# A change to a kernel

A Trainium2 kernel in Tile. Each change is traced through the code before it is run; then its result is given, and at the end why.

## The inputs

From the reference program:

~~~python
D_MODEL = 1024
BATCH = 1
SEQ = 1024
DEPTH = 1
GRID_W = 64
CTX_LEN = 256
D_POOL = 1024
POOL_GROUPS = 4
POOL_WINDOWS = (2, 4, 8, 16)
POOL_GW = D_POOL // POOL_GROUPS
D_LRU = 1024
LRU_BLOCKS = 8
LRU_BW = D_LRU // LRU_BLOCKS
LRU_CONV_W = 4
LRU_C = 8.0
D_FF = 3 * D_MODEL
FFN_CONV_W = 3
N_MOD = 6
EPS = 1e-6
D_IN = D_POOL + 2 * D_LRU + 2 * D_MODEL
SPLITS = (D_POOL, D_POOL + D_LRU, D_POOL + 2 * D_LRU, D_POOL + 2 * D_LRU + D_MODEL)
kernel_name = 'hybrid_pool_rglru_convffn_dit_block'
_drawn_inputs = setup_inputs
def setup_inputs(seed: int = 0) -> dict:
    key = jax.random.key(seed)
    ks = jax.random.split(key, 32)
    f32 = jnp.float32
    def nrm(k, shape, scale):
        return jax.random.normal(k, shape, f32) * scale
    p_lam = jax.random.uniform(ks[19], (DEPTH, 2, D_LRU), f32, 0.9, 0.999)
    return {
        'x': nrm(ks[0], (BATCH, SEQ, D_MODEL), 1.0),
        'c': nrm(ks[1], (BATCH, D_MODEL), 1.0),
        'ctx': nrm(ks[2], (BATCH, CTX_LEN, D_MODEL), 1.0),
        'c_ctx': nrm(ks[3], (D_MODEL,), 1.0),
        'w_mod': nrm(ks[4], (DEPTH, D_MODEL, N_MOD * D_MODEL), D_MODEL ** -0.5),
        'b_mod': nrm(ks[5], (DEPTH, N_MOD * D_MODEL), 0.01),
        'g_pre_mix': 1.0 + nrm(ks[6], (DEPTH, D_MODEL), 0.05),
        'g_post_mix': 1.0 + nrm(ks[7], (DEPTH, D_MODEL), 0.05),
        'g_pre_ffn': 1.0 + nrm(ks[8], (DEPTH, D_MODEL), 0.05),
        'g_post_ffn': 1.0 + nrm(ks[9], (DEPTH, D_MODEL), 0.05),
        'w_in': nrm(ks[10], (DEPTH, D_MODEL, D_IN), D_MODEL ** -0.5),
        'pool_w': nrm(ks[11], (DEPTH, POOL_GROUPS, POOL_GW, POOL_GW), POOL_GW ** -0.5),
        'pool_scale': 1.0 + nrm(ks[12], (DEPTH, D_POOL), 0.1),
        'lru_conv_w': nrm(ks[13], (DEPTH, LRU_CONV_W, D_LRU), LRU_CONV_W ** -0.5),
        'lru_conv_b': nrm(ks[14], (DEPTH, D_LRU), 0.01),
        'lru_wa': nrm(ks[15], (DEPTH, 2, LRU_BLOCKS, LRU_BW, LRU_BW), LRU_BW ** -0.5),
        'lru_ba': nrm(ks[16], (DEPTH, 2, D_LRU), 0.01),
        'lru_wx': nrm(ks[17], (DEPTH, 2, LRU_BLOCKS, LRU_BW, LRU_BW), LRU_BW ** -0.5),
        'lru_bx': nrm(ks[18], (DEPTH, 2, D_LRU), 0.01),
        'lru_lambda': jnp.log(p_lam) - jnp.log1p(-p_lam),
        'w_proj_pool': nrm(ks[20], (DEPTH, D_POOL, D_MODEL), D_POOL ** -0.5),
        'w_proj_lru': nrm(ks[21], (DEPTH, D_LRU, D_MODEL), D_LRU ** -0.5),
        'w_out': nrm(ks[22], (DEPTH, D_MODEL, D_MODEL), D_MODEL ** -0.5),
        'w_up': nrm(ks[23], (DEPTH, D_MODEL, 2 * D_FF), D_MODEL ** -0.5),
        'ffn_conv_w': nrm(ks[24], (DEPTH, FFN_CONV_W, FFN_CONV_W, 1, D_FF), 1.0 / FFN_CONV_W),
        'ffn_conv_b': nrm(ks[25], (DEPTH, D_FF), 0.01),
        'w_down': nrm(ks[26], (DEPTH, D_FF, D_MODEL), D_FF ** -0.5),
    }
def setup_inputs(seed=0):
    import zlib
    import numpy as np
    out = dict(_drawn_inputs(seed))
    spreads = {}
    factors = {'ctx': 22.851,
     'b_mod': 3.164,
     'lru_conv_b': 6.088,
     'lru_ba': 64.0,
     'lru_bx': 39.628,
     'ffn_conv_b': 8.0}
    for name, (base, spread) in spreads.items():
        noise = np.random.default_rng([zlib.crc32(name.encode()), seed]).standard_normal(out[name].shape)
        drawn = base * np.exp(spread * noise) if base else spread * noise
        out[name] = __import__('jax').numpy.asarray(drawn.astype(out[name].dtype))
    for name, factor in factors.items():
        out[name] = (out[name] * factor).astype(out[name].dtype)
    return out
~~~

## The kernel

This version passes the check below.

~~~python
from contextlib import ExitStack
import concourse.bass as bass
import concourse.tile as tile
from concourse import mybir
from concourse.masks import make_identity
from concourse._compat import with_exitstack
F32 = mybir.dt.float32
F32R = mybir.dt.float32r
AF = mybir.ActivationFunctionType
ALU = mybir.AluOpType
PSUM = bass.MemoryType.PSUM
D = 1024
SEQ = 1024
CTX = 256
P = 128
KT = 8
ROWS = 16
COLS = 64
NF = 24
NB = 8
WINDOWS = (2, 4, 8, 16)
EPS = 1e-6
SX = SEQ + CTX
_VEC_PARTS = [
    ("b_mod", 16), ("g_pre_mix", 8), ("pool_scale", 8), ("lru_conv_w", 32), ("lru_conv_b", 8),
    ("lru_ba", 16), ("lru_bx", 16), ("lam", 16), ("ffn_conv_w", 216), ("ffn_conv_b", 24), ("cc", 16),
]
VOFF = {}
_o = 0
for _n, _w in _VEC_PARTS:
    VOFF[_n] = _o
    _o += _w
NV = _o
@with_exitstack
def block_kernel(ctx: ExitStack, tc: tile.TileContext, x, cx, vecs, rowv, icnt, w_mod1, w_mod, w_in, pool_w,
                 lru_w, w_pp, w_pl, w_out, w_up, w_down, out):
    nc = tc.nc
    V, A, G, T = nc.vector, nc.scalar, nc.gpsimd, nc.tensor
    cpool = ctx.enter_context(tc.tile_pool(name="cpool", bufs=1))
    gpool = ctx.enter_context(tc.tile_pool(name="gpool", bufs=1))
    small = ctx.enter_context(tc.tile_pool(name="small", bufs=1))
    H = lambda name: gpool.tile([P, 2, KT, 2, 512], F32R, name=name, tag="H")
    vec = cpool.tile([P, NV], F32, name="vec")
    nc.sync.dma_start(vec, vecs)
    def vcol(name, i, n=1):
        return vec[:, VOFF[name] + i:VOFF[name] + i + n]
    ident = cpool.tile([P, P], F32, name="ident")
    make_identity(nc, ident)
    yl_d = tc.dram_tile([KT, P, 2, SEQ], F32, name="yl_d")
    yp_d = tc.dram_tile([KT, P, 2, SEQ], F32, name="yp_d")
    sg_d = tc.dram_tile([KT, P, 2, SEQ], F32, name="sg_d")
    gl_d = tc.dram_tile([KT, P, SEQ], F32, name="gl_d")
    m_d = tc.dram_tile([KT, P, 2, SEQ], F32, name="m_d")
    x1_d = tc.dram_tile([SEQ, D], F32, name="x1_d")
    row_d = tc.dram_tile([4, D], F32, name="row_d")
    nm = [0]
    def uid(s):
        nm[0] += 1
        return f"{s}{nm[0]}"
    def f32(ap):
        return ap.bitcast(F32)
    def split(hi, lo, src):
        A.copy(hi, src)
        V.tensor_sub(lo, src, f32(hi))
    def load_w(src, n=1024, tag="whl", bufs=3, pool=None, raw=None):
        if raw is None:
            raw = gpool.tile([P, n], F32, name=uid("raw"), tag="raw", bufs=3)
        nc.sync.dma_start(raw, src)
        w = (pool or gpool).tile([P, 2, n], F32R, name=uid("whl"), tag=tag, bufs=bufs)
        split(w[:, 0, :], w[:, 1, :], raw)
        return w
    def rstd_of(ss, n):
        nb = 3 if n == 1 else 1
        ms = small.tile([P, n], F32, name=uid("ms"), tag=f"ms{n}", bufs=nb)
        V.tensor_scalar(ms, ss, 1.0 / D, EPS, op0=ALU.mult, op1=ALU.add)
        y = small.tile([P, n], F32, name=uid("rs"), tag=f"rs{n}", bufs=nb)
        A.activation(y, ms, AF.Sqrt)
        V.reciprocal(y, y)
        q = small.tile([P, n], F32, name=uid("q"), tag=f"q{n}", bufs=nb)
        V.tensor_mul(q, y, y)
        V.tensor_mul(q, q, ms)
        V.tensor_scalar(q, q, -0.5, 1.5, op0=ALU.mult, op1=ALU.add)
        V.tensor_mul(y, y, q)
        return y
    cs = cpool.tile([P, KT, 2], F32, name="cs")
    ccv = vcol("cc", 0, 16).rearrange("p (k s) -> p k s", s=2)
    S1 = cpool.tile([P, KT, 2], F32, name="S1")
    B1 = cpool.tile([P, KT, 2], F32, name="B1")
    n4 = cpool.tile([P, 16], F32, name="n4")
    p4 = cpool.tile([P, 16], F32, name="p4")
    n8 = cpool.tile([P, 16], F32, name="n8")
    hba = vcol("lru_ba", 0, 32)
    def normed_rows(src, tok_tile, dst, junk, pt_tile, n_tok):
        tiles = []
        ss = small.tile([P, n_tok], F32, name=uid("ss"), tag=f"ss{n_tok}")
        for j in range(n_tok):
            xs = tok_tile()
            nc.sync.dma_start(xs, src[j * P:(j + 1) * P, :])
            A.activation(junk(), xs.rearrange("p (a b) -> p a b", b=512), AF.Square, accum_out=ss[:, j:j + 1])
            tiles.append(xs)
        r = rstd_of(ss, n_tok)
        for j, xs in enumerate(tiles):
            V.tensor_scalar(xs, xs, r[:, j:j + 1], None, op0=ALU.mult)
            for a in range(2):
                pt = pt_tile()
                for k in range(4):
                    T.transpose(pt[:, k, :], xs[:, (4 * a + k) * P:(4 * a + k + 1) * P], ident)
                cp = A.copy if a == 0 else V.tensor_copy
                cp(dst[:, 4 * a:4 * a + 4, j * P:(j + 1) * P], pt)
    def modulate(dst_hi, dst_lo, src, k, which):
        A.activation(dst_hi, src, AF.Identity, scale=S1[:, k, which:which + 1], bias=B1[:, k, which:which + 1])
        G.tensor_scalar(src, src, S1[:, k, which:which + 1], B1[:, k, which:which + 1],
                        op0=ALU.mult, op1=ALU.add)
        V.tensor_sub(dst_lo, src, f32(dst_hi))
    hx = H("hx")
    zctx = tc.tile_pool(name="zc", bufs=1, reuse_waits="tile")
    zc = zctx.__enter__()
    hc = [zc.tile([P, KT, CTX], F32R, name=f"hc{i}", tag=f"hc{i}") for i in range(2)]
    p1ctx = tc.tile_pool(name="z1p", bufs=3, space=PSUM, reuse_waits="tile")
    pp = p1ctx.__enter__()
    pt_tile = lambda: pp.tile([P, 4, P], F32, name=uid("pt"), tag="py", bufs=2)
    with tc.tile_pool(name="z0", bufs=1, reuse_waits="tile") as zp:
        sg = small.tile([P, 16], F32, name="sgc", tag="t16")
        A.activation(sg, vcol("cc", 0, 16), AF.Sigmoid)
        V.tensor_mul(cs, ccv, sg.rearrange("p (k s) -> p k s", s=2))
        csr = zp.tile([P, 2, KT, 2], F32R, name="csr", tag="csr")
        split(csr[:, 0], csr[:, 1], cs)
        xT = [zp.tile([P, KT, 512], F32, name=f"xT{h}", tag=f"xT{h}") for h in range(2)]
        w4 = lambda: zp.tile([P, 1024], F32, name=uid("w4"), tag="w4", bufs=7)
        junk = lambda: hx[:, 1, 0:2, 0, :]
        bm = vcol("b_mod", 0, 16)
        pre = []
        def mod_block(j):
            mt = pp.tile([P, 512], F32, name=uid("mt"), tag="py", bufs=2)
            for a in range(2):
                wm = w4()
                nc.sync.dma_start(wm, w_mod1[j, a])
                wmr = zp.tile([P, 2, 1024], F32R, name=uid("wmr"), tag="wmr", bufs=3)
                split(wmr[:, 0, :], wmr[:, 1, :], wm)
                for kk in range(4):
                    for i, (ci, wi) in enumerate(((0, 0), (0, 1), (1, 0))):
                        T.matmul(mt[0:2, 0:256], csr[:, ci, 4 * a + kk, :], wmr[:, wi, kk * 256:(kk + 1) * 256],
                                 start=(a == 0 and kk == 0 and i == 0), stop=(a == 1 and kk == 3 and i == 2))
            msb = zp.tile([2, 256], F32, name=uid("msb"), tag="msb", bufs=2)
            V.tensor_copy(msb, mt[0:2, 0:256])
            for a in range(2):
                T.transpose(mt[:, 256 + 2 * a:258 + 2 * a], msb[:, a * P:(a + 1) * P], ident[0:2, 0:2])
            V.tensor_scalar(B1[:, j, :], mt[:, 256:258], bm[:, j:j + 1], None, op0=ALU.add)
            V.tensor_scalar(S1[:, j, :], mt[:, 258:260], bm[:, 8 + j:9 + j], 1.0, op0=ALU.add, op1=ALU.add)
            V.tensor_scalar(S1[:, j, :], S1[:, j, :], vcol("g_pre_mix", j), None, op0=ALU.mult)
        def mod_x(h, k):
            modulate(hx[:, h, k, 0, :], hx[:, h, k, 1, :], xT[h][:, k, :], k, 0)
        X0, XJ, WJ = 2, 7, 2
        for j in range(KT):
            if j == X0:
                normed_rows(x[0:512, :], w4, xT[0], junk, pt_tile, 4)
                for k in range(j):
                    mod_x(0, k)
            if j == XJ:
                normed_rows(x[512:1024, :], w4, xT[1], junk, pt_tile, 4)
                for k in range(j):
                    mod_x(1, k)
            mod_block(j)
            if j >= X0:
                mod_x(0, j)
            if j >= XJ:
                mod_x(1, j)
            if j == WJ:
                pre = [load_w(w_in[u]) for u in (6, 7, 22)]
    def unit_mm(ps, w, act, n_act=2, extra=None, half_outer=False):
        wv = w.rearrange("p h (k c) -> p h k c", c=P)
        mm = None
        if half_outer:
            for h in range(n_act):
                for k in range(KT):
                    for i, (wi, ai) in enumerate(((0, 0), (0, 1), (1, 0))):
                        mm = T.matmul(ps[:, h * 512:(h + 1) * 512], wv[:, wi, k, :], act(h, k, ai),
                                      start=(k == 0 and i == 0), stop=(k == KT - 1 and i == 2))
            return mm
        for k in range(KT):
            for i, (wi, ai) in enumerate(((0, 0), (0, 1), (1, 0))):
                st, sp = (k == 0 and i == 0), (k == KT - 1 and i == 2)
                for h in range(n_act):
                    mm = T.matmul(ps[:, h * 512:(h + 1) * 512], wv[:, wi, k, :], act(h, k, ai), start=st, stop=sp)
                if extra is not None:
                    mm = T.matmul(extra[0], wv[:, wi, k, :], extra[1](k, ai), start=st, stop=sp)
        return mm
    hx_act = lambda h, k, i: hx[:, h, k, i, :]
    ones = cpool.tile([P, P], F32, name="ones")
    G.memset(ones, 1.0)
    def mod_steps(zp, pp, rng, nbuf):
        def row(i):
            t = gpool.tile([1, D], F32, name=uid("rowb"), tag="raw", bufs=3)
            nc.sync.dma_start(t, rowv[i:i + 1, :])
            return t
        for j in rng:
            acc = zp.tile([P, D], F32, name=uid("acc"), tag="acc", bufs=1)
            for k in range(KT):
                raw = gpool.tile([P, D], F32, name=uid("rawm"), tag="raw", bufs=3)
                nc.sync.dma_start(raw, w_mod[k * P:(k + 1) * P, j * D:(j + 1) * D])
                if k == 0:
                    V.tensor_scalar(acc, raw, cs[:, k, 0:1], None, op0=ALU.mult)
                else:
                    V.scalar_tensor_tensor(acc, raw, cs[:, k, 0:1], acc, op0=ALU.mult, op1=ALU.add)
                yield
            ps = pp.tile([P, SEQ], F32, name=uid("pm"), tag="pu", bufs=nbuf)
            for h in range(2):
                T.matmul(ps[:, h * 512:(h + 1) * 512], ones, acc[:, h * 512:(h + 1) * 512],
                         start=True, stop=True)
            o = acc[0:1, :]
            V.tensor_add(o, ps[0:1, :], row(j))
            if j == 0:
                V.tensor_mul(o, o, row(4))
            elif j == 2:
                V.scalar_tensor_tensor(o, o, 1.0, row(5), op0=ALU.add, op1=ALU.mult)
            elif j == 3:
                V.tensor_mul(o, o, row(6))
            G.dma_start(row_d[j:j + 1, :], o)
            yield
    def some(gen, n):
        for _ in range(n):
            next(gen, None)
    with tc.tile_pool(name="z1", bufs=1, reuse_waits="tile") as zp:
        n_unit = [0]
        mods = mod_steps(zp, pp, (0, 1), 3)
        wload = lambda u: pre.pop(0) if pre else load_w(w_in[u])
        def gate_unit(which, c):
            w = wload(24 + 8 * which + c)
            ps = pp.tile([P, SEQ], F32, name=uid("pg"), tag="pu")
            mm = unit_mm(ps, w, hx_act)
            s = zp.tile([P, SEQ], F32, name=uid("sg"), tag="sg", bufs=2)
            A.activation(s, ps, AF.Tanh, scale=0.5)
            G.dma_start(sg_d[c, :, which, :], s)
            return mm
        ds, pws, invs = {}, {}, {}
        def pool_unit(c):
            g = c // 2
            w = WINDOWS[g]
            wt = wload(c)
            ps = pp.tile([P, SEQ], F32, name=uid("pu"), tag="pu")
            n_unit[0] += 1
            mm = unit_mm(ps, wt, hx_act, half_outer=n_unit[0] <= NHO)
            pr = w // 2
            nr = ROWS + w - 1
            up = zp.tile([P, nr, COLS], F32, name=uid("up"), tag="up", bufs=2)
            G.memset(up[:, 0:pr, :], 0.0)
            if nr > pr + ROWS:
                G.memset(up[:, pr + ROWS:nr, :], 0.0)
            A.copy(up[:, pr:pr + ROWS, :], ps.rearrange("p (r w) -> p r w", w=COLS))
            if c % 2 == 0:
                inv = zp.tile([P, SEQ], F32, name=uid("inv"), tag="inv")
                nc.sync.dma_start(inv, icnt[g:g + 1, :].to_broadcast([P, SEQ]))
                praw = zp.tile([P, 512], F32, name=uid("praw"), tag="praw")
                nc.sync.dma_start(praw, pool_w[g])
                pw = zp.tile([P, 2, 512], F32R, name=uid("pw"), tag="pw", bufs=1)
                split(pw[:, 0, :], pw[:, 1, :], praw)
                pws[g] = pw.rearrange("p h (o k c) -> p h o k c", o=2, k=2)
                invs[g] = inv
            inv = invs[g]
            ncl = COLS + w - 1
            q = zp.tile([P, ROWS, ncl], F32, name=uid("q"), tag="q", bufs=2)
            G.memset(q[:, :, 0:pr], 0.0)
            if ncl > pr + COLS:
                G.memset(q[:, :, pr + COLS:ncl], 0.0)
            xa = zp.tile([P, 2048], F32, name=uid("xa"), tag="xa", bufs=2)
            cur, n, step = up, nr, 1
            while step < w:
                n -= step
                if 2 * step == w:
                    dst = q[:, :, pr:pr + COLS]
                else:
                    dst = xa[:, 0:n * COLS].rearrange("p (r w) -> p r w", w=COLS)
                V.tensor_add(dst, cur[:, 0:n, :], cur[:, step:step + n, :])
                cur, step = dst, 2 * step
            n, step = ncl, 1
            xv = xa[:, 0:SEQ].rearrange("p (r w) -> p r w", w=COLS)
            while step < w:
                n -= step
                dst = xv if 2 * step == w else q[:, :, 0:n]
                V.tensor_add(dst, q[:, :, 0:n], q[:, :, step:step + n])
                step *= 2
            V.tensor_mul(xa[:, 0:SEQ], xa[:, 0:SEQ], inv)
            V.tensor_sub(xv, xv, up[:, pr:pr + ROWS, :])
            d = zp.tile([P, 2, SEQ], F32R, name=uid("d"), tag="d", bufs=2)
            split(d[:, 0, :], d[:, 1, :], xa[:, 0:SEQ])
            ds[c] = d
            return mm
        def ug_unit(c):
            wu = wload(16 + c)
            pu = pp.tile([P, SEQ], F32, name=uid("pu"), tag="pu")
            n_unit[0] += 1
            mm = unit_mm(pu, wu, hx_act, half_outer=n_unit[0] <= NHO)
            gl = zp.tile([P, SEQ], F32, name=uid("gl"), tag="sg", bufs=2)
            A.activation(gl, pu, AF.Gelu_apprx_tanh)
            G.dma_start(gl_d[c], gl)
            return mm
        def pool_out(g, after):
            pw = pws.pop(g)
            for o in range(2):
                c = 2 * g + o
                yp = zp.tile([P, 2, SEQ], F32R, name=uid("yp"), tag="yp", bufs=1)
                for h in range(2):
                    hs = slice(h * 512, (h + 1) * 512)
                    ps = pp.tile([P, 512], F32, name=uid("pw"), tag="py", bufs=2)
                    with tc.issue_after(after.ins):
                        for k in range(2):
                            for i, (wi, ai) in enumerate(((0, 0), (0, 1), (1, 0))):
                                T.matmul(ps, pw[:, wi, o, k, :], ds[2 * g + k][:, ai, hs],
                                         start=(k == 0 and i == 0), stop=(k == 1 and i == 2))
                    A.activation(yp[:, 0, hs], ps, AF.Copy, scale=vcol("pool_scale", c))
                    V.scalar_tensor_tensor(yp[:, 1, hs], ps, vcol("pool_scale", c), f32(yp[:, 0, hs]),
                                           op0=ALU.mult, op1=ALU.subtract)
                G.dma_start(yp_d[c], f32(yp))
        def ctx_norm():
            xcT = zp.tile([P, KT, CTX], F32, name="xcT", tag="xa", bufs=2)
            normed_rows(cx, lambda: zp.tile([P, D], F32, name=uid("xs"), tag="sg", bufs=2), xcT,
                        lambda: pp.tile([P, 2, 512], F32, name=uid("jk"), tag="pu"), pt_tile, 2)
            for k in range(KT):
                modulate(hc[0][:, k, :], hc[1][:, k, :], xcT[:, k, :], k, 1)
        NHO = 2
        SEQN = "p6 p7 u6 g6 u7 g7 p4 o3 p5 u4 c m u5 m p2 o2 p3 u2 m u3 m p0 o1 p1 u0 m u1 m o0".split()
        mm = None
        for s_ in SEQN:
            kind, n = s_[0], int(s_[1:] or 0)
            if kind == "p":
                mm = pool_unit(n)
            elif kind == "u":
                mm = ug_unit(n)
            elif kind == "g":
                mm = gate_unit(0, n)
            elif kind == "o":
                pool_out(n, mm)
            elif kind == "c":
                ctx_norm()
            else:
                some(mods, 3)
    lam = vcol("lam", 0, 16)
    tt = lambda s: small.tile([P, 16], F32, name=uid(s), tag=s, bufs=1)
    e = tt("sp_e")
    V.tensor_scalar(e, lam, -1.0, None, op0=ALU.mult)
    V.tensor_tensor(e, e, lam, op=ALU.min)
    A.activation(e, e, AF.Exp)
    u1 = tt("sp_u")
    V.tensor_scalar(u1, e, 1.0, None, op0=ALU.add)
    l1 = tt("sp_l")
    A.activation(l1, u1, AF.Ln)
    V.tensor_scalar(u1, u1, -1.0, None, op0=ALU.add)
    eq = tt("sp_q")
    V.tensor_scalar(eq, u1, 0.0, None, op0=ALU.is_equal)
    V.tensor_add(u1, u1, eq)
    V.reciprocal(u1, u1)
    V.tensor_mul(l1, l1, u1)
    V.tensor_add(l1, l1, eq)
    V.tensor_mul(l1, l1, e)
    V.tensor_scalar(u1, lam, -1.0, 0.0, op0=ALU.mult, op1=ALU.max)
    V.tensor_add(l1, l1, u1)
    V.tensor_scalar(p4, l1, 4.0, None, op0=ALU.mult)
    V.tensor_scalar(n4, l1, -4.0, None, op0=ALU.mult)
    V.tensor_scalar(n8, l1, -8.0, None, op0=ALU.mult)
    V.tensor_scalar(hba, hba, 0.5, None, op0=ALU.mult)
    p1ctx.__exit__(None, None, None)
    with tc.tile_pool(name="z2", bufs=1, reuse_waits="tile") as zp, \
            tc.tile_pool(name="z2p", bufs=1, space=PSUM, reuse_waits="tile") as pp:
        hc_act = lambda k, i: hc[i][:, k, :]
        def gate_unit(which, c):
            w = load_w(w_in[24 + 8 * which + c])
            ps = pp.tile([P, SEQ], F32, name=uid("pg"), tag="pu", bufs=2)
            unit_mm(ps, w, hx_act)
            s = zp.tile([P, SEQ], F32, name=uid("sg"), tag="sg", bufs=2)
            A.activation(s, ps, AF.Tanh, scale=0.5)
            G.dma_start(sg_d[c, :, which, :], s)
        LC = SEQ
        def lru_in(c):
            xp = zp.tile([P, 2, SX], F32R, name=uid("xp"), tag="xp", bufs=1)
            xc = zp.tile([P, SX], F32, name=uid("xc"), tag="xc", bufs=2)
            wt = load_w(w_in[8 + c])
            wg = load_w(lru_w[c], 512, tag="wg", bufs=1, pool=zp).rearrange("p h (m c) -> p h m c", c=P)
            ps = pp.tile([P, SEQ], F32, name=uid("pu"), tag="pu", bufs=2)
            pc = pp.tile([P, CTX], F32, name=uid("pc"), tag="pcu")
            unit_mm(ps, wt, hx_act, extra=(pc, hc_act))
            cw = lambda j: vcol("lru_conv_w", j * 8 + c)
            for o, n, p in ((0, SEQ, ps), (LC, CTX, pc)):
                A.activation(xc[:, o:o + n], p, AF.Identity, scale=cw(2), bias=vcol("lru_conv_b", c))
                for j, s in ((0, 2), (1, 1)):
                    V.scalar_tensor_tensor(xc[:, o + s:o + n], p[:, 0:n - s], cw(j), xc[:, o + s:o + n],
                                           op0=ALU.mult, op1=ALU.add)
                V.scalar_tensor_tensor(xc[:, o:o + n - 1], p[:, 1:n], cw(3), xc[:, o:o + n - 1],
                                       op0=ALU.mult, op1=ALU.add)
            split(xp[:, 0, :], xp[:, 1, :], xc)
            return xp, xc, wg
        def lru_scan(c, xp, xc, wg):
            th2 = zp.tile([P, 2, SX], F32, name=uid("th"), tag="th", bufs=1)
            rs, is_ = [], []
            for d in range(2):
                for m, boff, tag in ((d, 0, "r"), (2 + d, 16, "i")):
                    alt = c == KT - 1 and m != d
                    pg = pp.tile([P, SEQ], F32, name=uid("pg"), tag="pu" if alt else "pg", bufs=2 if alt else 1)
                    pgc = pp.tile([P, CTX], F32, name=uid("pc"), tag="pcu" if alt else "pc")
                    for i, (wi, ai) in enumerate(((0, 0), (0, 1), (1, 0))):
                        for h in range(2):
                            T.matmul(pg[:, h * 512:(h + 1) * 512], wg[:, wi, m, :],
                                     xp[:, ai, h * 512:(h + 1) * 512], start=(i == 0), stop=(i == 2))
                        T.matmul(pgc, wg[:, wi, m, :], xp[:, ai, LC:SX], start=(i == 0), stop=(i == 2))
                    t = zp.tile([P, SX], F32, name=uid(tag), tag=tag, bufs=3 if tag == "i" else 2)
                    bc = hba[:, boff + d * 8 + c:boff + d * 8 + c + 1]
                    A.activation(t[:, 0:SEQ], pg, AF.Tanh, scale=0.5, bias=bc)
                    A.activation(t[:, LC:SX], pgc, AF.Tanh, scale=0.5, bias=bc)
                    (rs if tag == "r" else is_).append(t)
                r, i_ = rs[d], is_[d]
                cv = lambda t: t[:, d * 8 + c:d * 8 + c + 1]
                V.scalar_tensor_tensor(i_, i_, 1.0, xc, op0=ALU.add, op1=ALU.mult)
                th = th2[:, d, :]
                A.activation(th, r, AF.Tanh, scale=cv(p4), bias=cv(p4))
                A.activation(r, r, AF.Exp, scale=cv(n4), bias=cv(n4))
                a2 = zp.tile([P, SX], F32, name=uid("a2"), tag="a2", bufs=1)
                G.tensor_mul(a2, r, r)
                V.scalar_tensor_tensor(th, a2, 1.0, th, op0=ALU.add, op1=ALU.mult)
            A.activation(th2, th2, AF.Sqrt, scale=0.25)
            for d in range(2):
                r, i_, th = rs[d], is_[d], th2[:, d, :]
                V.tensor_mul(th, th, i_)
                if d == 0:
                    V.tensor_tensor_scan(i_[:, LC:SX], r[:, LC:SX], th[:, LC:SX], 0.0, op0=ALU.mult, op1=ALU.add)
                    V.tensor_tensor_scan(i_[:, 0:SEQ], r[:, 0:SEQ], th[:, 0:SEQ], i_[:, SX - 1:SX],
                                         op0=ALU.mult, op1=ALU.add)
                else:
                    rv = lambda t, a, b: t[:, a:b][:, ::-1]
                    V.tensor_tensor_scan(rv(i_, LC, SX), rv(r, LC, SX), rv(th, LC, SX), 0.0,
                                         op0=ALU.mult, op1=ALU.add)
                    V.tensor_tensor_scan(rv(i_, 0, SEQ), rv(r, 0, SEQ), rv(th, 0, SEQ), i_[:, LC:LC + 1],
                                         op0=ALU.mult, op1=ALU.add)
            gl = zp.tile([P, SEQ], F32, name=uid("gl"), tag="gl", bufs=1)
            nc.sync.dma_start(gl, gl_d[c])
            y = is_[0][:, 0:SEQ]
            V.tensor_add(y, y, is_[1][:, 0:SEQ])
            V.tensor_mul(y, y, gl)
            yl = zp.tile([P, 2, SEQ], F32R, name=uid("yl"), tag="ylp")
            split(yl[:, 0, :], yl[:, 1, :], y)
            G.dma_start(yl_d[c], f32(yl))
        gq = [(0, c) for c in range(6)] + [(1, c) for c in range(KT)]
        mods = mod_steps(zp, pp, (2, 3), 2)
        cur = lru_in(0)
        for c in range(KT):
            some(mods, 3)
            nxt = lru_in(c + 1) if c + 1 < KT else None
            lru_scan(c, *cur)
            cur = nxt
            if len(gq) > 6:
                gate_unit(*gq.pop(0))
    zctx.__exit__(None, None, None)
    pq = ctx.enter_context(tc.tile_pool(name="pq", bufs=1, space=PSUM, reuse_waits="tile"))
    def pbank(tag, shape=None):
        return pq.tile(shape or [P, D], F32, name=uid("p" + tag), tag=tag, bufs=2 if tag == "b" else 1)
    with tc.tile_pool(name="pj", bufs=1, reuse_waits="tile") as zp:
        NSG, NMQ = 5, 2
        yps = []
        for c in range(KT):
            t = zp.tile([P, 2, SEQ], F32R, name=uid("yps"), tag="big", bufs=8)
            G.dma_start(t, yp_d[c])
            yps.append(t)
        for j, (which, c) in enumerate(gq):
            w = load_w(w_in[24 + 8 * which + c])
            ps = pbank("bbcdbb"[j])
            unit_mm(ps, w, hx_act)
            s = zp.tile([P, SEQ], F32, name=uid("sg"), tag="mq", bufs=NMQ)
            A.activation(s, ps, AF.Tanh, scale=0.5)
            G.dma_start(sg_d[c, :, which, :], s)
        hy = H("hy")
        for c in range(KT):
            for i in range(2):
                G.dma_start(hy[:, :, c, i, :], yl_d[c, :, i, :].rearrange("p (h t) -> p h t", h=2))
        mps = {}
        def sg_load(which, c):
            s = zp.tile([P, SEQ], F32, name=uid("sgp"), tag="sgp", bufs=NSG)
            nc.sync.dma_start(s, sg_d[c, :, which, :])
            return s
        def pp_unit(c):
            s = sg_load(0, c)
            w = load_w(w_pp[c])
            ps = pbank("cd"[c % 2])
            unit_mm(ps, w, lambda h, k, i: yps[k][:, i, h * 512:(h + 1) * 512])
            V.scalar_tensor_tensor(s, s, 1.0, ps, op0=ALU.add, op1=ALU.mult)
            mps[c] = s
        def pl_unit(c):
            mp = mps.pop(c)
            s = sg_load(1, c)
            w = load_w(w_pl[c])
            ps = pbank("b")
            unit_mm(ps, w, lambda h, k, i: hy[:, h, k, i, :])
            V.scalar_tensor_tensor(s, s, 1.0, ps, op0=ALU.add, op1=ALU.mult)
            V.tensor_add(s, s, mp)
            mh = zp.tile([P, SEQ], F32R, name=uid("mh"), tag="mq", bufs=NMQ)
            ml = zp.tile([P, SEQ], F32R, name=uid("ml"), tag="mq", bufs=NMQ)
            A.activation(mh, s, AF.Copy, scale=0.5)
            V.scalar_tensor_tensor(ml, s, 0.5, f32(mh), op0=ALU.mult, op1=ALU.subtract)
            G.dma_start(m_d[c, :, 0, :], f32(mh))
            G.dma_start(m_d[c, :, 1, :], f32(ml))
            return mh, ml
        wo = []
        for c in range(4):
            pp_unit(c)
        for c in range(KT):
            m_last = pl_unit(c)
            if c < 4:
                pp_unit(c + 4)
            if c >= 4 and c < 6:
                for k in range(4 * c - 16, 4 * c - 12):
                    wo.append(load_w(w_out[k * P:(k + 1) * P, :], tag="big", bufs=8, pool=zp))
        bcs = []
        for j in range(3):
            t = zp.tile([P, D], F32, name=f"bc{j}", tag=f"bc{j}")
            nc.sync.dma_start(t, row_d[j:j + 1, :].to_broadcast([P, D]))
            bcs.append(t)
        ga1g, B2, S2 = bcs
        h2 = H("h2")
        xos = []
        LATE = 5
        def h2_tile(t, after):
            pt = pbank("c", [P, KT, P])
            with tc.issue_after(after.ins):
                for k in range(KT):
                    T.transpose(pt[:, k, :], xos[t][:, k * P:(k + 1) * P], ident)
            hs_, o = t // 4, (t % 4) * P
            n = 4 if t == 7 else KT
            for k in range(0, KT, n):
                hi, lo = h2[:, hs_, k:k + n, 0, o:o + P], h2[:, hs_, k:k + n, 1, o:o + P]
                A.copy(hi, pt[:, k:k + n, :])
                V.tensor_sub(lo, pt[:, k:k + n, :], f32(hi))
        for t in range(8):
            mh = [zp.tile([P, KT, P], F32R, name=uid("mH"), tag="sgp", bufs=NSG) for i in range(2)]
            nl = KT - 1 if t < 2 else KT
            for i in range(2):
                G.dma_start(mh[i][:, 0:nl, :], m_d[0:nl, :, i, t * P:(t + 1) * P].rearrange("c p s -> p c s"))
                if t < 2:
                    V.tensor_copy(mh[i][:, nl, :], f32(m_last[i][:, t * P:(t + 1) * P]))
            ps = pbank("b")
            for k in range(KT):
                for i, (ai, wi) in enumerate(((0, 0), (0, 1), (1, 0))):
                    for h in range(2):
                        mm = T.matmul(ps[:, h * 512:(h + 1) * 512], mh[ai][:, k, :], wo[k][:, wi, h * 512:(h + 1) * 512],
                                 start=(k == 0 and i == 0), stop=(k == KT - 1 and i == 2))
            xr = gpool.tile([P, D], F32, name=uid("xr"), tag="raw", bufs=3)
            nc.sync.dma_start(xr, x[t * P:(t + 1) * P, :])
            xo = zp.tile([P, D], F32, name=uid("xo"), tag="mq", bufs=NMQ)
            ss = small.tile([P, 1], F32, name=uid("ss"), tag="ss1", bufs=3)
            A.activation(xo, ps, AF.Square, accum_out=ss)
            r = rstd_of(ss, 1)
            V.scalar_tensor_tensor(xo, ps, r[:, 0:1], ga1g, op0=ALU.mult, op1=ALU.mult)
            V.tensor_add(xr, xr, xo)
            G.dma_start(x1_d[t * P:(t + 1) * P, :], xr)
            ss = small.tile([P, 1], F32, name=uid("ss"), tag="ss1", bufs=3)
            A.activation(xo, xr, AF.Square, accum_out=ss)
            r = rstd_of(ss, 1)
            hp = xo if t >= LATE else xr
            V.scalar_tensor_tensor(hp, xr, r[:, 0:1], S2, op0=ALU.mult, op1=ALU.mult)
            V.tensor_add(hp, hp, B2)
            xos.append(hp)
            if t >= 2:
                h2_tile(t - 2, mm)
        h2_act = lambda h, k, i: h2[:, h, k, i, :]
        def half(ps, w, h):
            wv = w.rearrange("p h (k c) -> p h k c", c=P)
            for k in range(KT):
                for i, (wi, ai) in enumerate(((0, 0), (0, 1), (1, 0))):
                    mm = T.matmul(ps[:, h * 512:(h + 1) * 512], wv[:, wi, k, :], h2_act(h, k, ai),
                                  start=(k == 0 and i == 0), stop=(k == KT - 1 and i == 2))
            return mm
        w0 = [load_w(w_up[f], raw=zp.tile([P, 1024], F32, name=uid("raw"), tag="sgp", bufs=NSG)) for f in (0, NF)]
        ps0 = [pbank("b"), pbank("b")]
        h2_tile(6, half(ps0[0], w0[0], 0))
        h2_tile(7, half(ps0[1], w0[1], 0))
    with tc.tile_pool(name="ff", bufs=1, reuse_waits="tile") as zp:
        facc = [zp.tile([P, D], F32, name=f"facc{t}", tag=f"facc{t}") for t in range(8)]
        gu = {}
        def up_unit(f):
            if f == 0:
                pg, pu = ps0
                half(pg, w0[0], 1)
                half(pu, w0[1], 1)
            else:
                wgt = load_w(w_up[f])
                pg = pbank("c")
                wu = load_w(w_up[NF + f])
                pu = pbank("d")
                unit_mm(pg, wgt, h2_act)
                unit_mm(pu, wu, h2_act)
            gc = zp.tile([P, 2, SEQ], F32, name=uid("gc"), tag="gc", bufs=3)
            cw = lambda i, j: vcol("ffn_conv_w", (i * 3 + j) * NF + f)
            A.copy(gc[:, 0, :], pg)
            A.activation(gc[:, 1, :], pg, AF.Identity, scale=cw(1, 1), bias=vcol("ffn_conv_b", f))
            gv = gc[:, 0, :].rearrange("p (r w) -> p r w", w=COLS)
            cv = gc[:, 1, :].rearrange("p (r w) -> p r w", w=COLS)
            for i in range(3):
                for j in range(3):
                    if i == 1 and j == 1:
                        continue
                    dr, dc = i - 1, j - 1
                    r0, r1 = max(0, -dr), ROWS - max(0, dr)
                    c0, c1 = max(0, -dc), COLS - max(0, dc)
                    o = cv[:, r0:r1, c0:c1]
                    V.scalar_tensor_tensor(o, gv[:, r0 + dr:r1 + dr, c0 + dc:c1 + dc], cw(i, j), o,
                                           op0=ALU.mult, op1=ALU.add)
            A.activation(gc[:, 0, :], gc[:, 1, :], AF.Gelu_apprx_tanh)
            V.tensor_mul(gc[:, 1, :], gc[:, 0, :], pu)
            g2 = zp.tile([P, 2, SEQ], F32R, name=uid("gu"), tag="gu", bufs=4)
            split(g2[:, 0, :], g2[:, 1, :], gc[:, 1, :])
            gu[f] = g2
        def down(fs):
            ws = [load_w(w_down[f * P:(f + 1) * P, :], tag="wd", bufs=2, pool=zp) for f in fs]
            first, last = fs[0] == 0, fs[-1] == NF - 1
            ga = None
            if last:
                ga = zp.tile([P, D], F32, name="ga2g", tag="gc", bufs=3)
                nc.sync.dma_start(ga, row_d[3:4, :].to_broadcast([P, D]))
                xrs = []
                for q in range(3):
                    t2 = gpool.tile([P, 2, D], F32, name=uid("xr"), tag="whl", bufs=3)
                    nc.sync.dma_start(t2, x1_d[2 * q * P:2 * (q + 1) * P, :].rearrange("(a p) d -> p a d", p=P))
                    xrs += [t2[:, 0, :], t2[:, 1, :]]
                for t in (6, 7):
                    t1 = gpool.tile([P, D], F32, name=uid("xr"), tag="raw", bufs=3)
                    nc.sync.dma_start(t1, x1_d[t * P:(t + 1) * P, :])
                    xrs.append(t1)
            for t in range(8):
                ps = pbank("b")
                n = 3 * len(fs)
                for q, f in enumerate(fs):
                    for i, (ai, wi) in enumerate(((0, 0), (0, 1), (1, 0))):
                        for h in range(2):
                            T.matmul(ps[:, h * 512:(h + 1) * 512], gu[f][:, ai, t * P:(t + 1) * P],
                                     ws[q][:, wi, h * 512:(h + 1) * 512],
                                     start=(q == 0 and i == 0), stop=(q * 3 + i == n - 1))
                if first:
                    A.copy(facc[t], ps)
                    continue
                V.tensor_add(facc[t], facc[t], ps)
                if last:
                    xr = xrs[t]
                    ss = small.tile([P, 1], F32, name=uid("ss"), tag="ss1", bufs=3)
                    jk = zp.tile([P, D], F32, name=uid("jk"), tag="gc", bufs=3)
                    A.activation(jk, facc[t], AF.Square, accum_out=ss)
                    r = rstd_of(ss, 1)
                    V.scalar_tensor_tensor(facc[t], facc[t], r[:, 0:1], ga, op0=ALU.mult, op1=ALU.mult)
                    (V if t == 7 else G).tensor_add(xr, xr, facc[t])
                    nc.sync.dma_start(out[t * P:(t + 1) * P, :], xr)
        for f in range(NF):
            up_unit(f)
            if f % 2 == 1 and f >= 3:
                down((f - 3, f - 2))
        down((NF - 2, NF - 1))
_ORDER = ["x", "cx", "vecs", "rowv", "icnt", "w_mod1", "w_mod", "w_in", "pool_w", "lru_w", "w_pp", "w_pl",
          "w_out", "w_up", "w_down"]
def _layout(inputs):
    import numpy as np
    a = {k: np.asarray(v) for k, v in inputs.items()}
    def units(w):
        n = w.shape[1] // P
        return np.ascontiguousarray(w.reshape(KT, P, n, P).transpose(2, 1, 0, 3).reshape(n, P, KT * P))
    def cols(v):
        v = v.reshape(-1, P)
        return v.T
    parts = {
        "b_mod": cols(a["b_mod"][0][:2 * D]),
        "g_pre_mix": cols(a["g_pre_mix"][0]),
        "pool_scale": cols(a["pool_scale"][0]),
        "lru_conv_w": cols(a["lru_conv_w"][0]),
        "lru_conv_b": cols(a["lru_conv_b"][0]),
        "lru_ba": cols(a["lru_ba"][0]),
        "lru_bx": cols(a["lru_bx"][0]),
        "lam": cols(a["lru_lambda"][0]),
        "ffn_conv_w": cols(a["ffn_conv_w"][0]),
        "ffn_conv_b": cols(a["ffn_conv_b"][0]),
        "cc": np.stack([a["c"][0].reshape(KT, P), a["c_ctx"].reshape(KT, P)], axis=2).transpose(1, 0, 2).reshape(P, 16),
    }
    vecs = np.ascontiguousarray(np.concatenate([parts[n] for n, _ in _VEC_PARTS], axis=1))
    rowv = np.ascontiguousarray(np.stack(
        [a["b_mod"][0][(2 + j) * D:(3 + j) * D] for j in range(4)]
        + [a["g_post_mix"][0], a["g_pre_ffn"][0], a["g_post_ffn"][0]]))
    icnt = np.zeros((4, SEQ), np.float32)
    for g, w in enumerate(WINDOWS):
        def cnt(n):
            p = np.arange(n)
            return np.clip(p + w - w // 2, 0, n) - np.clip(p - w // 2, 0, n)
        icnt[g] = (1.0 / (cnt(ROWS)[:, None] * cnt(COLS)[None, :])).reshape(-1).astype(np.float32)
    wm1 = np.ascontiguousarray(
        a["w_mod"][0][:, :2 * D].reshape(2, 4, P, 2, KT, P).transpose(4, 0, 2, 1, 3, 5).reshape(KT, 2, P, 1024))
    pw = a["pool_w"][0].reshape(4, 2, P, 2, P).transpose(0, 2, 3, 1, 4).reshape(4, P, 512)
    wa, wx = a["lru_wa"][0], a["lru_wx"][0]
    lw = np.stack([wa[0], wa[1], wx[0], wx[1]], axis=2).reshape(NB, P, 512)
    return {
        "x": np.ascontiguousarray(a["x"][0]), "cx": np.ascontiguousarray(a["ctx"][0]),
        "vecs": vecs, "rowv": rowv, "icnt": icnt,
        "w_mod1": wm1, "w_mod": np.ascontiguousarray(a["w_mod"][0][:, 2 * D:]), "w_in": units(a["w_in"][0]),
        "pool_w": np.ascontiguousarray(pw), "lru_w": np.ascontiguousarray(lw),
        "w_pp": units(a["w_proj_pool"][0]), "w_pl": units(a["w_proj_lru"][0]),
        "w_out": np.ascontiguousarray(a["w_out"][0]), "w_up": units(a["w_up"][0]),
        "w_down": np.ascontiguousarray(a["w_down"][0]),
    }
def kernel(**inputs):
    import numpy as np
    import concourse.bacc as _bacc
    from concourse.bass_utils import run_bass_kernel_spmd as _run
    nc = _bacc.Bacc("TRN2", target_bir_lowering=False, num_devices=1)
    data = _layout(inputs)
    arrays, args = {}, []
    for name in _ORDER:
        arr = data[name]
        arrays[f"in_{name}_dram"] = arr
        args.append(nc.dram_tensor(f"in_{name}_dram", arr.shape, mybir.dt.from_np(arr.dtype), kind="ExternalInput").ap())
    args.append(nc.dram_tensor("out_0_dram", (SEQ, D), F32, kind="ExternalOutput").ap())
    with tile.TileContext(nc) as tc:
        block_kernel(tc, *args)
    r = _run(nc, [arrays], core_ids=[0])
    return np.asarray(r.results[0]["out_0_dram"]).reshape(1, SEQ, D)
~~~

## The check

Each version is built for the chip and then run in the instruction-level simulator with its race detector on. The run must end, and the outputs must be finite and agree with the reference within bounds. A version can fail by a data race, a semaphore race, a deadlock, NaN or inf, wrong values, a read of memory that it has not written, or a refusal by the build. The simulator fills memory that was never written with NaN and refuses most reads of bytes that still belong to an earlier tile. Tile gives a tile its slot at its first write; tiles of one tag take their slots in the order in which the code first writes them, while other ready work may be reordered; a deadlock over slots is found when the kernel is built.

## Change 1, to the kernel above

~~~diff
--- before.py
+++ after.py
@@ -90,23 +90,22 @@
     p4 = cpool.tile([P, 16], F32, name="p4")
     n8 = cpool.tile([P, 16], F32, name="n8")
     hba = vcol("lru_ba", 0, 32)
-    def normed_rows(src, tok_tile, dst, junk, pt_tile, n_tok):
-        tiles = []
-        ss = small.tile([P, n_tok], F32, name=uid("ss"), tag=f"ss{n_tok}")
-        for j in range(n_tok):
-            xs = tok_tile()
+    def norm_rows(src, tiles, junk):
+        ss = small.tile([P, len(tiles)], F32, name=uid("ss"), tag=f"ss{len(tiles)}")
+        for j, xs in enumerate(tiles):
             nc.sync.dma_start(xs, src[j * P:(j + 1) * P, :])
-            A.activation(junk(), xs.rearrange("p (a b) -> p a b", b=512), AF.Square, accum_out=ss[:, j:j + 1])
-            tiles.append(xs)
-        r = rstd_of(ss, n_tok)
+            A.activation(junk, xs.rearrange("p (a b) -> p a b", b=512), AF.Square, accum_out=ss[:, j:j + 1])
+        r = rstd_of(ss, len(tiles))
         for j, xs in enumerate(tiles):
             V.tensor_scalar(xs, xs, r[:, j:j + 1], None, op0=ALU.mult)
-            for a in range(2):
+    def transpose_rows(tiles, dst, pt_tile, n):
+        for j, xs in enumerate(tiles):
+            for a in range(0, KT, n):
                 pt = pt_tile()
-                for k in range(4):
-                    T.transpose(pt[:, k, :], xs[:, (4 * a + k) * P:(4 * a + k + 1) * P], ident)
+                for k in range(n):
+                    T.transpose(pt[:, k, :], xs[:, (a + k) * P:(a + k + 1) * P], ident)
                 cp = A.copy if a == 0 else V.tensor_copy
-                cp(dst[:, 4 * a:4 * a + 4, j * P:(j + 1) * P], pt)
+                cp(dst[:, a:a + n, j * P:(j + 1) * P], pt)
     def modulate(dst_hi, dst_lo, src, k, which):
         A.activation(dst_hi, src, AF.Identity, scale=S1[:, k, which:which + 1], bias=B1[:, k, which:which + 1])
         G.tensor_scalar(src, src, S1[:, k, which:which + 1], B1[:, k, which:which + 1],
@@ -127,7 +126,8 @@
         split(csr[:, 0], csr[:, 1], cs)
         xT = [zp.tile([P, KT, 512], F32, name=f"xT{h}", tag=f"xT{h}") for h in range(2)]
         w4 = lambda: zp.tile([P, 1024], F32, name=uid("w4"), tag="w4", bufs=7)
-        junk = lambda: hx[:, 1, 0:2, 0, :]
+        junk = hx[:, 1, 0:2, 0, :]
+        pt0 = [pp.tile([P, KT, P], F32, name=uid("pt"), tag="pu") for _ in range(4)]
         bm = vcol("b_mod", 0, 16)
         pre = []
         def mod_block(j):
@@ -153,11 +153,15 @@
         X0, XJ, WJ = 2, 7, 2
         for j in range(KT):
             if j == X0:
-                normed_rows(x[0:512, :], w4, xT[0], junk, pt_tile, 4)
+                tiles = [w4() for _ in range(4)]
+                norm_rows(x[0:512, :], tiles, junk)
+                transpose_rows(tiles, xT[0], lambda: pt0.pop(0), KT)
                 for k in range(j):
                     mod_x(0, k)
             if j == XJ:
-                normed_rows(x[512:1024, :], w4, xT[1], junk, pt_tile, 4)
+                tiles = [w4() for _ in range(4)]
+                norm_rows(x[512:1024, :], tiles, junk)
+                transpose_rows(tiles, xT[1], pt_tile, 4)
                 for k in range(j):
                     mod_x(1, k)
             mod_block(j)
@@ -223,7 +227,7 @@
     with tc.tile_pool(name="z1", bufs=1, reuse_waits="tile") as zp:
         n_unit = [0]
         mods = mod_steps(zp, pp, (0, 1), 3)
-        wload = lambda u: pre.pop(0) if pre else load_w(w_in[u])
+        wload = lambda u: wq.pop(0)
         def gate_unit(which, c):
             w = wload(24 + 8 * which + c)
             ps = pp.tile([P, SEQ], F32, name=uid("pg"), tag="pu")
@@ -298,7 +302,8 @@
             pw = pws.pop(g)
             for o in range(2):
                 c = 2 * g + o
-                yp = zp.tile([P, 2, SEQ], F32R, name=uid("yp"), tag="yp", bufs=1)
+                tag = ("xa", 2) if c == 1 else ("yp", 1)
+                yp = zp.tile([P, 2, SEQ], F32R, name=uid("yp"), tag=tag[0], bufs=tag[1])
                 for h in range(2):
                     hs = slice(h * 512, (h + 1) * 512)
                     ps = pp.tile([P, 512], F32, name=uid("pw"), tag="py", bufs=2)
@@ -311,17 +316,31 @@
                     V.scalar_tensor_tensor(yp[:, 1, hs], ps, vcol("pool_scale", c), f32(yp[:, 0, hs]),
                                            op0=ALU.mult, op1=ALU.subtract)
                 G.dma_start(yp_d[c], f32(yp))
+        ctx_t = {}
         def ctx_norm():
+            xs = zp.tile([P, 2, D], F32, name="xs", tag="yp", bufs=1)
             xcT = zp.tile([P, KT, CTX], F32, name="xcT", tag="xa", bufs=2)
-            normed_rows(cx, lambda: zp.tile([P, D], F32, name=uid("xs"), tag="sg", bufs=2), xcT,
-                        lambda: pp.tile([P, 2, 512], F32, name=uid("jk"), tag="pu"), pt_tile, 2)
+            ctx_t["x"], ctx_t["T"] = [xs[:, 0, :], xs[:, 1, :]], xcT
+            norm_rows(cx, ctx_t["x"], xcT[:, 0:4, :].rearrange("p (a b) c -> p a (b c)", a=2))
+        def ctx_mod(after):
+            xcT = ctx_t["T"]
+            with tc.issue_after(after.ins):
+                transpose_rows(ctx_t["x"], xcT, pt_tile, 4)
             for k in range(KT):
                 modulate(hc[0][:, k, :], hc[1][:, k, :], xcT[:, k, :], k, 1)
         NHO = 2
-        SEQN = "p6 p7 u6 g6 u7 g7 p4 o3 p5 u4 c m u5 m p2 o2 p3 u2 m u3 m p0 o1 p1 u0 m u1 m o0".split()
+        steps = "p6 p7 u6 g6 u7 g7 p4 o3 p5 u4 c u5 t m p2 o2 p3 u2 m u3 m p0 o1 p1 u0 m u1 m o0".split()
+        base = {"p": 0, "u": 16, "g": 24}
+        order = [base[s_[0]] + int(s_[1:]) for s_ in steps if s_[0] in base]
+        wq = pre
+        n_ld = len(pre)
         mm = None
-        for s_ in SEQN:
+        for s_ in steps:
             kind, n = s_[0], int(s_[1:] or 0)
+            if kind in base:
+                while n_ld < len(order) and len(wq) < 3:
+                    wq.append(load_w(w_in[order[n_ld]]))
+                    n_ld += 1
             if kind == "p":
                 mm = pool_unit(n)
             elif kind == "u":
@@ -332,6 +351,8 @@
                 pool_out(n, mm)
             elif kind == "c":
                 ctx_norm()
+            elif kind == "t":
+                ctx_mod(mm)
             else:
                 some(mods, 3)
     lam = vcol("lam", 0, 16)
~~~

### Trace

1. The hunks in order.
- `normed_rows` splits into `norm_rows` (load, Square into a fixed `junk`, scale) and `transpose_rows` (groups of `n` transposes per PSUM tile).
- `junk` becomes an AP; `pt0` is four PSUM tiles `[P, KT, P]` of tag "pu" in pool z1p.
- At `X0` the transposes use `pt0` with n=8; at `XJ`, `pt_tile` with n=4.
- `wload` pops from `wq`.
- `yp` for c == 1 takes tag "xa" (bufs 2).
- `ctx_norm` uses `xs` on tag "yp" and junk inside `xcT`; `ctx_mod` is new, under `issue_after`.
- The steps gain "t"; weights on tags "raw" and "whl" are prefetched three deep.

2. PSUM space. `pt0` is 8 × 128 × 4 = 4096 bytes, the size of the `[P, SEQ]` tiles of "pu". With bufs 3 that is 6 banks, and "py" holds 2, so the total is still 8. Each transpose writes 512 bytes at k × 512, inside one bank.

3. Four `pt0` tiles in three slots: a deadlock? A slot is given at first write. Tile j is written by 8 transposes and read by one `A.copy`, since `a` takes only 0. Tile 3 waits for tile 0's copy, which needs only tile 0's transposes and `xT[0]`. `pop(0)` runs exactly four times. The copy has shape `[P, 8, 128]` on both sides and reads 1024 fp32 elements of PSUM on ScalarE, as `A.copy(hi, pt[:, k:k + n, :])` in `h2_tile` does, within the 4K PSUM free size of the Trainium skill's ScalarE: Activation LUTs page.

4. The "w4" tiles are made earlier but first written in the same order as before. Four are live until their transposes, of 7 slots. At `XJ`, a = 0, 4 reproduces the old indices. `junk` is `hx[:, 1, 0:2, 0, :]`, overwritten by `mod_x(1, k)` only after the last `norm_rows` call that takes this `junk`.

5. Weight order. `order` = 6, 7, 22, 30, 23, 31, 4, 5, 20, 21, 2, 3, 18, 19, 0, 1, 16, 17, which is 18 entries. `pre` holds 6, 7, 22, matching the first three. `wq = pre` is defined before the first call of `wload`. At p6 the queue has 3, pop gives 6. At p7 it has 2, load 30, pop gives 7. At u6 load 23, pop 22; at g6 load 31, pop 30 = 24 + 6. The last load (17) comes at p1's step: queue 1, 16, 17, popped by p1, u0, u1. Every unit gets its own weight.

6. "whl" slots (bufs 3). The load at step i is for unit i+2, with units i and i+1 resident, so it takes the slot of unit i−1. That unit's matmuls precede it in program order. They need a "pu" slot whose reader also precedes. No cycle arises. "raw" tiles are released by their `split`, which waits only on that "whl" slot; `rawm` and `rowb` follow in code order.

7. Tag "yp" (bufs 1). Order of first writes: o3's two tiles, `xs`, o2's two, o1's two, then c = 0. `xs` is 2 × 1024 × 4 = 8192 bytes, equal to `yp`. It is released after the transposes of step t; o2 comes three steps later. `xs` waits only on the `G.dma_start(yp_d[7], ...)` read.

8. That wait sits on a `nc.sync.dma_start` into `xs`: does it block what o3 needs? o3's matmuls follow p4's last matmul and need `pw`, `ds[6]`, `ds[7]`, all loaded earlier. Step c stands after p5 and u4, so nothing that o3 needs is queued behind it.

9. Tag "xa" (bufs 2, 8192 bytes; `xcT` is 8 × 256 × 4 = 8192 and `yp` is 8192). Tile calls: p6, p7, p4, p5, `xcT`, p2, p3, p0, p1, `yp` c=1. `xcT` is live from c to t, with only u5 between, which takes no "xa" tile. p2 takes the other slot, and p3 takes `xcT`'s after the `modulate` calls. For p0 and p1 (w = 2): the row loop runs once with `2 * step == w`, writing `q`; the column loop writes `xv`, so `xa` is written and then released by `split(d...)`. `yp` c=1 then finds a slot. The call passes bufs=2, equal to the other uses. The tag now mixes F32 and F32R tiles; "big", "whl" and "mq" already mix in part ("mq" holds `s` F32 and `mh` F32R), and slots are sized by bytes.

10. Junk inside `xcT`. `xcT[:, 0:4, :]` is `[P, 4, 256]`, contiguous; with a=2, b=2 it becomes `[P, 2, 512]`, matching `xs.rearrange("p (a b) -> p a b", b=512)` of a `[P, 1024]` slice. Both Squares write it on ScalarE. Later `cp(dst[:, 0:4, j*P:(j+1)*P], pt)` for j = 0, 1 overwrites all of it, and `V.tensor_copy` fills rows 4 to 7. Every byte read by `modulate` is a transposed value, and Tile tracks the write-after-write inside the one tile.

11. `issue_after(after.ins)` in `ctx_mod`: `mm` is u5's last matmul, returned by `ug_unit`. The edge covers only TensorE instructions, the 16 transposes. Does u5 depend on them? u5 needs weight 21, loaded at p5's step, and a "pu" slot held last by earlier units. The transposes take "py" tiles, whose previous users (o3) ran before. Two slots serve four tiles, each freed by its copy. u5 has no path from the transposes, so no cycle forms.

12. "py" order afterwards: o2's `ps` tiles follow p2's matmul and are first written after the ctx tiles, as the code orders them. p2's matmuls need weight 2 and a "pu" slot (u5, `pm`); none waits on o2.

13. The m steps: the new list has c u5 t m, p2 o2 p3 u2 m u3 m, u0 m u1 m, which is 5 m's. The old list had "c m u5 m", then m, m, m, m, which is 6. Each m advances `mods` by 3, so the total falls from 18 to 15.

14. `mod_steps(zp, pp, (0, 1), 3)` yields 8 times in the k loop and once at the end per j: 18 yields. Calls 1 to 8 are j=0's k steps, call 9 finishes j=0 and writes `row_d[0]`. Calls 10 to 15 are j=1, k = 0 to 5. The steps k = 6, 7 and `G.dma_start(row_d[j:j + 1, :], o)` for j=1 are never traced. The name `mods` is then rebound to `mod_steps(zp, pp, (2, 3), 2)`, which writes rows 2 and 3 only.

15. The read: `nc.sync.dma_start(t, row_d[j:j + 1, :].to_broadcast([P, D]))` for j in range(3) reads `row_d[1]` into `bc1`, which is `B2`. No instruction writes that row. `V.tensor_add(hp, hp, B2)` would carry the NaN fill into `h2` and every output row. The half-built `acc` has writers and is released normally, so the build has no cause in the printed lines to stop.

16. Weighing. Slots, banks and weight order close in steps 2 to 12. The lost m step leaves `row_d[1]` unwritten on every schedule. The first faulty event is the DMA that reads it. Whether the simulator refuses that DRAM read or passes the NaN fill on is not settled by the printed lines. Never-written memory is stated to be filled with NaN, and refusal is stated for bytes of an earlier tile; `row_d` is a DRAM tile with no earlier owner. The forecast is therefore NaN through `B2`, with a flagged unwritten read as the near alternative.

Verdict before the run: it produces NaN or inf (chance of passing: 2 in 100).

### Result

The version produced NaN or inf.

~~~text
NonfiniteError: row_d_79 has 131072 nan elements, 100%
~~~

## Trying a fix

Steps 13 to 15 found it: `row_d_79` is the DRAM tile `row_d`, and 131072 is 128 × 1024, the elements of one broadcast read of its unwritten row 1. A repair can supply the sixth "m"; the slot after "c" is its place in the unchanged kernel.

~~~diff
--- before.py
+++ after.py
@@ -330,5 +330,5 @@
                 modulate(hc[0][:, k, :], hc[1][:, k, :], xcT[:, k, :], k, 1)
         NHO = 2
-        steps = "p6 p7 u6 g6 u7 g7 p4 o3 p5 u4 c u5 t m p2 o2 p3 u2 m u3 m p0 o1 p1 u0 m u1 m o0".split()
+        steps = "p6 p7 u6 g6 u7 g7 p4 o3 p5 u4 c m u5 t m p2 o2 p3 u2 m u3 m p0 o1 p1 u0 m u1 m o0".split()
         base = {"p": 0, "u": 16, "g": 24}
         order = [base[s_[0]] + int(s_[1:]) for s_ in steps if s_[0] in base]
~~~

Six "m" steps give 18 advances, which equals the 18 yields of `mods`, so `row_d[1]` is written before its read. The list of weights is unchanged, since "m" is not in `base`. The restored step adds three `rawm` loads on tag "raw" between the `xs` loads and u5; u5's weight is already loaded at p5, and no PSUM tile is taken there. The remaining risk is a fault after the row read that the first one hid. Chance of passing: 93 in 100.

The patched version passed the check.

The run confirms that the sixth "m" closes the fault and that no second one hid behind it; the patched version was not run on a chip. It is a cure, since row 1 is now computed and stored. It gives up only the change's removal of one "m"; the prefetch, `pt0` and the split context steps stay. `some(mods, 3)` after the step loop, still inside the `z1` block, is another place to mend; it was not run. The place of the restored step was not tested alone.

## Why change 1 failed

The deciding rule comes from the code: a generator traces only as far as `next` is called, so `some(mods, 3)` has to run often enough for every yield before `mods` is rebound. Before the change six "m" steps gave exactly that count, with none to spare.

A chip would be harmed too (not run): `B2` would hold whatever bytes lay in that DRAM row, and `V.tensor_add(hp, hp, B2)` carries them into `h2`.

The trace in hindsight. Steps 13 to 15 decided it.

Two steps are false in a detail that did not touch the verdict. Step 9 lists "big" among the tags that mix dtypes, but its tiles (`yps` and the `w_out` weights from `load_w`) are all F32R; of the three tags named, only "whl" and "mq" mix. Step 12 names `pm` among the holders of a "pu" slot before p2, but in the failing version `pm` is first traced in call 9, at the m after u3, and in the patched version at the m after u2; the three "pu" tiles before p2 are those of p5, u4 and u5.

The result settles the doubt of step 16: the read was reported as NaN. Step 9 rested partly on other tags mixing dtypes, and step 11 on a path argument for the edges of `issue_after`; the patched version keeps those lines and passed.

To carry over. When a step list that advances a generator by a fixed count is edited, count the `next` calls against the yields, and confirm that the last store in the generator is traced before its DRAM row is read.
